# A change to a kernel

A Trainium2 kernel in raw Bass. Each change is traced through the code before it is run; then its result is given, and at the end why.

## The inputs

From the reference program:

~~~python
D_MODEL = 1024
BATCH = 1
SEQ = 512
DEPTH = 2
HEAD_DIM = 64
N_GROUP_HEADS = 4
GROUP_WIDTH = N_GROUP_HEADS * HEAD_DIM
MIX_WIDTH = 4 * GROUP_WIDTH
MLA_Q_RANK = 256
MLA_KV_RANK = 128
MLA_NOPE = 64
MLA_ROPE = 32
MLA_V = 64
SWA_KV_HEADS = 2
SWA_WINDOW = 128
IDX_HEADS = 8
IDX_DIM = 32
DSA_TOPK = 256
FOX_HEADS = 4
D_FF = 4 * D_MODEL
ROPE_THETA = 10000.0
Q_BLOCK = 128
EPS = 1e-6
IN_SPLITS = (
    MLA_Q_RANK, MLA_KV_RANK, MLA_ROPE,
    GROUP_WIDTH, SWA_KV_HEADS * HEAD_DIM, SWA_KV_HEADS * HEAD_DIM,
    GROUP_WIDTH, GROUP_WIDTH, GROUP_WIDTH, IDX_HEADS * IDX_DIM, IDX_DIM, IDX_HEADS,
    GROUP_WIDTH, GROUP_WIDTH, GROUP_WIDTH, FOX_HEADS,
)
IN_WIDTH = sum(IN_SPLITS)
DEPTH_2 = 1
HEADS_PER_GROUP = 8
ATTN_GROUPS = ((128, 1), (512, 4), (2048, 16))
N_GROUPS = len(ATTN_GROUPS)
N_ATTN_HEADS = N_GROUPS * HEADS_PER_GROUP
ATTN_WIDTH = HEADS_PER_GROUP * HEAD_DIM
QKV_WIDTH = N_GROUPS * 3 * ATTN_WIDTH
BLOCK = 128
POOL_WINDOWS = (2, 4, 8, 16)
def setup_inputs(seed=0):
    out = dict(first_inputs(seed))
    for name, value in second_inputs(seed + 1).items():
        if name != "x":
            out[name + "_2"] = value
    return out
def setup_inputs(seed=0):
    import zlib
    import numpy as np
    out = dict(_drawn_inputs(seed))
    spreads = {}
    factors = {'mla_q_norm': 8.0,
     'mla_kv_norm': 6.039,
     'swa_sinks': 8.0,
     'fox_b_f': 2.867,
     'norm_g_2': 3.683,
     'b_ada_2': 8.0,
     'pool_scale_2': 3.308}
    for name, (base, spread) in spreads.items():
        noise = np.random.default_rng([zlib.crc32(name.encode()), seed]).standard_normal(out[name].shape)
        drawn = base * np.exp(spread * noise) if base else spread * noise
        out[name] = __import__('jax').numpy.asarray(drawn.astype(out[name].dtype))
    for name, factor in factors.items():
        out[name] = (out[name] * factor).astype(out[name].dtype)
    return out
~~~

## The kernel

This version passes the check below. Parts that the changes do not touch are left out, as marked.

~~~python
from contextlib import ExitStack
import math
import numpy as np
import concourse.bass as bass
from concourse import mybir
F32 = mybir.dt.float32
F32R = mybir.dt.float32r
BF16 = mybir.dt.bfloat16
ALU = mybir.AluOpType
ACT = mybir.ActivationFunctionType
AX = mybir.AxisListType
P = 128
D_MODEL = 1024
SEQ = 512
DEPTH = 2
TT = SEQ // P
KT = D_MODEL // P
D_FF = 4 * D_MODEL
EPS = 1e-6
TOP_K = 128
HEADS = 4
HD = 64
MLA_ROPE = 32
MLA_QK = 96
ROUNDS = TOP_K // 8
FOX_K = HD + 2
NEG = -1e30
# ... lines 28 to 38 left out
HALF_K = KT // 2
RAW_SLOTS = 4
SPLIT_SLOTS = 2
# ... lines 42 to 45 left out
FFN_JOB = OUT_JOB + 2
FFN_GROUPS = 4
# ... lines 48 to 64 left out
    at, pt = qk_units(0), {}
# ... lines 66 to 79 left out
SM_EXP = 0
LAYER_SM = SM_EXP + 2 * TT
# ... lines 82 to 85 left out
    half = dim // 2
# ... lines 87 to 93 left out
    before = np.where(j > i, 0.0, NEG)
# ... lines 95 to 99 left out
B2_H = 8
B2_HEADS = B2_H * len(B2_WINDOW)
STRIDE = 4
NUM_BUCKETS = 32
SKEW = 3 * P
# ... lines 105 to 109 left out
COL_Z = 3 * 3 * D_ATTN
COL_U = COL_Z + D_ATTN
# ... lines 112 to 128 stand in the diff
assert TOTAL_PIECES % RAW_SLOTS == 0
def unit2(job):
    return UNIT0 + TT * job + TT * max(0, job - BRANCH if job < OUT2 else 2)
def piece2(job):
    return PIECE0 + 2 * job
# ... lines 134 to 136 left out
    return [(g, m, 2 * a, 2, 2 if m else 1) for m in range(TT) for a in range(2)]
# ... lines 138 to 145 stand in the diff
    hot = np.zeros((NUM_BUCKETS + 1, 3, SKEW), np.float32)
    for g, (win, dil) in enumerate(B2_WINDOW):
        step = dil if g < 2 else STRIDE
# ... lines 149 to 168 left out
FIRST_GROUP_PIECE = 2 * FFN_JOB
# ... lines 170 to 176 left out
UNITS_CREDIT, PAIR_CREDIT, IDX_CREDIT = TT, 2, 4
class Steps:
    def __init__(self, eng, sem):
        self.eng, self.sem, self.n = eng, sem, 0
    def done(self, ins):
        self.n += 1
        ins.then_inc(self.sem, 1)
        self.eng.wait_ge(self.sem, self.n)
# ... lines 185 to 187 left out
class Room:
    def __init__(self, nc, at):
        self.nc, self.at = nc, at
    def place(self, name, shape, dt=F32):
        t = self.nc.alloc_sbuf_tensor_at(name, shape, dt, offset=self.at)
        self.at += -(-(2 if dt == BF16 else 4) * math.prod(shape[1:]) // 32) * 32
        return t
def build(nc, A, out):
    ctx = ExitStack()
    with ctx:
        def sem(name):
            return ctx.enter_context(nc.semaphore(name))
        c_rope64 = nc.inline_tensor(rope_tables(HD), "rope64_table")
        c_rope32 = nc.inline_tensor(rope_tables(MLA_ROPE), "rope32_table")
        c_mask = nc.inline_tensor(mask_tables(), "mask_table")
# ... lines 203 to 208 stand in the diff
        raw = base.place("raw", [P, RAW_SLOTS, HALF_K, 512])
        w_hi = base.place("w_hi", [P, SPLIT_SLOTS, HALF_K, 512], F32R)
        w_lo = base.place("w_lo", [P, SPLIT_SLOTS, HALF_K, 512], F32R)
        masks = base.place("masks", [P, 5 * P])
        window, causal, upto = masks[:, 0:2 * P], masks[:, P:2 * P], masks[:, 2 * P:3 * P]
        ones, ident = masks[:, 3 * P:4 * P], masks[:, 4 * P:5 * P]
# ... lines 215 to 219 left out
        sumsq, var, std = (base.place(n, [P, TT]) for n in ("sumsq", "var", "std"))
        rstd, newton, inv_square = (base.place(n, [P, TT]) for n in ("rstd", "newton", "inv_square"))
# ... lines 222 to 227 stand in the diff
        hT_at = base.at
        room = Room(nc, hT_at)
        h_hi, h_lo = room.place("h_hi", [P, KT, SEQ], F32R), room.place("h_lo", [P, KT, SEQ], F32R)
        free_at = room.at
        room = Room(nc, hT_at)
# ... lines 233 to 236 left out
        room = Room(nc, free_at)
# ... lines 238 to 241 left out
        early = Room(nc, room.at)
        cqT, ckvT = early.place("cqT", [P, 2, SEQ]), early.place("ckvT", [P, SEQ])
        rows_v = room.place("rows_v", [P, TT, 512])
# ... lines 245 to 251 stand in the diff
        qiT, kiT = room.place("qiT", [P, 2, SEQ]), room.place("kiT", [P, SEQ])
# ... lines 253 to 260 left out
        room = Room(nc, xn_at)
# ... lines 262 to 280 stand in the diff
        sum_a, sum_b = room.place("sum_a", [P, TT, PACK]), room.place("sum_b", [P, TT, PACK])
        last_at = max(last_at, room.at)
        room = Room(nc, stage_at)
        at_hi, at_lo = room.place("at_hi", [P, 4, SEQ], F32R), room.place("at_lo", [P, 4, SEQ], F32R)
        pt_hi, pt_lo = room.place("pt_hi", [P, 4, SEQ], F32R), room.place("pt_lo", [P, 4, SEQ], F32R)
# ... lines 286 to 297 stand in the diff
        best, part_a, part_b = (room.place(n, [P, TT, B2_H]) for n in ("best", "part_a", "part_b"))
        G = ctx.enter_context(nc.psum_tensor("G", [P, 4, 512], F32))
        S = ctx.enter_context(nc.psum_tensor("S", [P, 4, 512], F32))
# ... lines 301 to 304 left out
        high_ready, low_ready = sem("high_ready"), sem("low_ready")
        pieces_asked = sem("pieces_asked")
        half_used = sem("half_used")
        bank_filled, bank_drained = sem("bank_filled"), sem("bank_drained")
        tr_filled, tr_drained = sem("tr_filled"), sem("tr_drained")
# ... lines 310 to 312 left out
        small_filled, small_drained = sem("small_filled"), sem("small_drained")
# ... lines 314 to 316 left out
        sumsq_ready, var_ready, std_ready, xn_ready, rstd_ready = (
# ... lines 318 to 321 left out
        mix_split = sem("mix_split")
        idx_rows_ready, gate_abs_ready, gate_exp_ready, log_f_ready = (
            sem(n) for n in ("idx_rows_ready", "gate_abs_ready", "gate_exp_ready", "log_f_ready"))
# ... lines 325 to 333 stand in the diff
        combine_max, combine_exp = sem("combine_max"), sem("combine_exp")
        pack_ready, pack_saved, pack_loaded = sem("pack_ready"), sem("pack_saved"), sem("pack_loaded")
        z_rows_ready, sigma_ready, pooled_ready = sem("z_rows_ready"), sem("sigma_ready"), sem("pooled_ready")
# ... lines 337 to 345 stand in the diff
                c0 = {Z_JOB: COL_Z, U_JOB: COL_U, ZP_JOB: COL_ZP, GATE_JOBS: COL_GA, GATE_JOBS + 1: COL_GA + 512,
                      GATE_JOBS + 2: COL_GP, GATE_JOBS + 3: COL_GP + 512}[job]
                w, k0 = A["w_in_2"], half * HALF_K
            elif job < OUT2:
                w, c0, k0 = A["w_pool_br_2"] if half else A["w_attn_br_2"], 512 * (job - BRANCH), 0
            else:
                w, c0, k0 = A["w_out_2"], 512 * (job - OUT2), half * HALF_K
            return w[0, k0 * P:(k0 + HALF_K) * P, c0:c0 + 512].rearrange("(k p) n -> p k n", p=P)
# ... lines 354 to 365 stand in the diff
                (gate_row[:], A["b_ada_2"][0:1, 2 * D_MODEL:3 * D_MODEL].broadcast_to([P, D_MODEL])),
                (pool_gain[:], column(A["pool_scale_2"][0, :])),
# ... lines 368 to 391 stand in the diff
                    sp.wait_ge(pack_saved, 16)
                    sp.dma_start(sum_b[:], merge_dram.rearrange("(t p) c -> p t c", p=P)).then_inc(pack_loaded, 16)
                if job == ZP_JOB:
                    sp.wait_ge(z_rows_ready, 1)
                    sp.dma_start(pool_w[:], A["pool_w_2"][0].rearrange("g c e -> c g e")).then_inc(pool_w_loaded, 16)
            for t in range(TT):
                sp.wait_ge(out_ready, t + 1)
                sp.dma_start(out[0, P * t:P * t + P, :], X[:, t, :]).then_inc(out_saved, 16)
            sp.wait_ge(out_saved, 16 * TT)
# ... lines 401 to 404 left out
        def second_scalar(act, split_high, square_sums, square_roots):
            def ahead(job, half):
                c = 2 * (job + 1) + half
                s = c % RAW_SLOTS
                act.wait_ge(raw_loaded[s], DEPTH * LAYER_LOADS[s] + 16 * (c // RAW_SLOTS + 1))
                if half:
                    act.wait_ge(bank_filled, unit2(job + 1))
                elif BRANCH <= job < OUT2:
                    act.wait_ge(bank_filled, unit2(job) + TT)
                else:
                    act.wait_ge(half_used, DEPTH * LAYER_JOBS + job + 1 - (2 if job >= OUT2 else 0))
                act.activation(w_hi[:, c % SPLIT_SLOTS], raw[:, c % RAW_SLOTS], ACT.Copy).then_inc(high_ready, 1)
            def columns_out(job, place, func=ACT.Copy, scale=1.0):
# ... lines 418 to 442 stand in the diff
                if k >= 2:
                    act.wait_ge(tr_drained, TR2_NORM + k - 1 + PAIR_CREDIT)
                act.activation(h_full[:, k % 2, :], S[:, k % 4, :], ACT.Identity, scale=mod[:, KT + k:KT + k + 1],
                               bias=mod[:, k:k + 1]).then_inc(full_ready, 1)
            for gn, g in enumerate(B2_GROUPS):
# ... lines 448 to 455 stand in the diff
                    it = item_base(g) + i
                    act.wait_ge(neg2_ready, it + 1)
                    for e in range(2):
                        part = own(g, by_tile(g, prob2[:, it % 2, e, :]), blocks)
                        for n in range(tiles):
                            h = 2 * (tile0 + n) + e
                            ins = act.activation(part[:, n, :], part[:, n, :], ACT.Exp,
                                                 bias=head_neg[:, g, m, h:h + 1],
                                                 accum_out=head_sum[:, g, m, h:h + 1])
# ... lines 465 to 489 left out
            for job in range(BRANCH, OUT2 + 1):
                ahead(job, 0)
# ... lines 492 to 506 stand in the diff
                dve.wait_ge(std_ready, root_no + 1)
# ... lines 508 to 540 stand in the diff
                dve.tensor_tensor(h_lo[:, k, :], h_full[:, k % 2, :], h_hi[:, k, :].bitcast(F32),
                                  ALU.subtract).then_inc(tr_drained, 1)
            def row_maxima(g, i):
                it = item_base(g) + i
                _, m, tile0, tiles, blocks = ITEMS2[g][i]
# ... lines 546 to 582 left out
            def combine(no, m_a, d_a, m_b, d_b, last):
# ... lines 584 to 602 left out
                for t in range(TT):
# ... lines 604 to 609 stand in the diff
                n = len(ITEMS2[g])
# ... lines 611 to 686 left out
            for j in range(2):
                for t in range(TT):
# ... lines 689 to 691 left out
                    dve.tensor_tensor(tmp, G[:, t, :], gate_row[:, at], ALU.mult).then_inc(bank_drained, 1)
                    dve.wait_ge(bank_drained, unit2(OUT2 + j) + t + 1 + UNITS_CREDIT)
# ... lines 694 to 736 stand in the diff
                pe.wait_ge(score_drained, SC0 + it + 1)
                q = slice(m, None, STRIDE) if g else slice(P * m, P * m + P)
# ... lines 739 to 771 left out
            for gn, g in enumerate(B2_GROUPS):
                all_drained(QKV + 3 * gn)
# ... lines 774 to 782 stand in the diff
# ... lines 783 to 857 left out
        def _(sp):
            def cols(w, l, half, c0, c1, k0=0):
                rows = slice((k0 + half * HALF_K) * P, (k0 + (half + 1) * HALF_K) * P)
# ... lines 861 to 864 left out
            for t in range(TT):
                sp.dma_start(X[:, t, :], A["x"][0, P * t:P * t + P, :]).then_inc(x_loaded, 16)
# ... lines 867 to 873 stand in the diff
# ... lines 874 to 884 left out
                    if c == 1:
                        sp.wait_ge(tr_drained, l * LAYER_TR + PAIR_CREDIT)
                        for dst, src in (
# ... lines 888 to 891 left out
                            (sinks[:], A["swa_sinks"][bass.ds(l, 1), :].broadcast_to([P, HEADS])),
# ... lines 893 to 904 stand in the diff
                        n0, kh = 512 * (job % 2), slice(half * HALF_K, (half + 1) * HALF_K)
# ... lines 906 to 908 left out
                        else:
# ... lines 910 to 915 stand in the diff
# ... lines 916 to 925 left out
            def scale_probs(i, done):
                pool.wait_ge(inv_ready, done + (i + 1))
# ... lines 928 to 934 stand in the diff
# ... lines 935 to 945 left out
        def _(act):
# ... lines 947 to 953 left out
            def square_sums(rows, tile_added=None):
                for t in range(TT):
                    if tile_added:
                        tile_added(t)
                    ins = act.activation(rows[:, t, :], X[:, t, :], ACT.Square, accum_out=sumsq[:, t:t + 1])
                ins.then_inc(sumsq_ready, 1)
            def square_roots(root_no):
                act.wait_ge(var_ready, root_no + 1)
                act.activation(std[:], var[:], ACT.Sqrt).then_inc(std_ready, 1)
            def high_T(gain, tr, first=0, end=KT):
                for k in range(first, end):
                    act.wait_ge(tr_filled, tr + (k + 1))
                    scale = 1.0 if gain is None else gain[:, k:k + 1]
                    act.activation(h_hi[:, k, :], S[:, k % 4, :], ACT.Copy, scale=scale).then_inc(hi_ready, 1)
            act.wait_ge(slots_cleared, 1)
            for c in range(2):
# ... lines 970 to 976 stand in the diff
                    c = 2 * (job + 1) + half
                    s = c % RAW_SLOTS
                    upto = loads_upto(c) if job + 1 < FFN_JOB else LOADS_TO_GROUPS[s] + 16
                    split_high(c, l * LAYER_LOADS[s] + upto, jobs + (job + 1))
# ... lines 981 to 1120 left out
        def _(dve):
# ... lines 1122 to 1139 left out
            def normal_rows(norm_no, root_no, rows):
                inverse_norms(norm_no, root_no)
                for t in range(TT):
                    ins = dve.tensor_scalar(rows[:, t, :], X[:, t, :], rstd[:, t:t + 1], None, ALU.mult)
                return ins
# ... lines 1145 to 1162 left out
            dve.wait_ge(x_loaded, 16 * TT)
# ... lines 1164 to 1170 stand in the diff
                    dve.wait_ge(bank_drained, unit + (TT * (job + 1) + UNITS_CREDIT))
                dve.wait_ge(params_loaded, l * 96 + 96)
# ... lines 1173 to 1178 stand in the diff
                dve.tensor_copy(k_idx4[:].rearrange("p t (c d) -> p t c d", c=4), key).then_inc(idx_rows_ready, 1)
# ... lines 1180 to 1304 left out
                for i in range(NI + 2):
# ... lines 1306 to 1318 left out
                    if i == ROUNDS:
                        mark(3)
                        dve.engine_nop().then_inc(heads_ready, 1)
                for k in range(KT):
# ... lines 1323 to 1330 stand in the diff
                        dve.scalar_tensor_tensor(dst, G[:, t, :], factor, dst, ALU.mult, ALU.add).then_inc(bank_drained, 1)
# ... lines 1332 to 1334 left out
                low_T(gain2, l * HI_PER_LAYER + 2 * KT, HALF_K, KT)
# ... lines 1336 to 1344 stand in the diff
                        step.done(dve.tensor_tensor(square[:], relu[:, n % 2, :], relu[:, n % 2, :], ALU.mult))
                        step.done(dve.tensor_copy(u_hi[:, n, :], square[:]))
                        dve.tensor_tensor(u_lo[:, n, :], square[:], u_hi[:, n, :].bitcast(F32),
                                          ALU.subtract).then_inc(hidden_split, 1)
# ... lines 1349 to 1356 stand in the diff
            def three(dst, a_hi, a_lo, b_hi, b_lo, first, last):
                pe.matmul(dst, a_hi, b_hi, start=first, stop=False)
                pe.matmul(dst, a_hi, b_lo, start=False, stop=False)
                return pe.matmul(dst, a_lo, b_hi, start=False, stop=last)
            def product(unit, number, operands, n=512, inputs_ready=None, between=None):
                for half in range(2):
                    if inputs_ready:
                        inputs_ready(half)
                    pe.wait_ge(low_ready, number + (half + 1 + RAW_SLOTS))
                    for t in range(TT):
                        if half == 0:
                            pe.wait_ge(bank_drained, unit + (t + 1))
                        for kk in range(HALF_K):
                            ins = three(G[:, t, 0:n], *operands(t, half * HALF_K + kk, half, kk),
                                        half == 0 and kk == 0, half == 1 and kk == HALF_K - 1)
                        if half:
                            ins.then_inc(bank_filled, 1)
                    if half == 0:
                        ins.then_inc(half_used, 1)
                        if between:
                            between()
# ... lines 1378 to 1380 left out
            def in_columns(hi, lo):
                return lambda t, k, s, kk: (w_hi[:, s, kk, P * t:P * t + P], w_lo[:, s, kk, P * t:P * t + P],
                                            hi[:, k, :], lo[:, k, :])
            def turn_unit(tr, bank, parts):
                pe.wait_ge(tr_drained, tr + 1)
                turn(bank, parts)
# ... lines 1387 to 1393 left out
            def turn_rows(tr, rows_of, first=0, end=KT):
                for k in range(first, end):
                    pe.wait_ge(tr_drained, tr + (max(k - 3, 0) + PAIR_CREDIT))
# ... lines 1397 to 1403 stand in the diff
                    n = PROJ_N[job]
                    product(unit + TT * job, number + 2 * job, in_rows(h_hi, h_lo, n), n, inputs_ready)
                pe.wait_ge(bank_drained, unit + (UNITS_CREDIT + 1 - TT))
                turn_rows(tr + TR_NORM1, x_columns, 0, HALF_K)
# ... lines 1408 to 1413 stand in the diff
                    turn_unit(tr + (TR_IDX + n), S[:, 2 + (TR_IDX + n) % 2, :],
# ... lines 1415 to 1562 left out
    arrays, ins, outs = {}, {}, []
# ... lines 1564 to 1566 left out
        ins[name] = nc.dram_tensor(f"in_{name}_dram", a.shape, _mybir.dt.from_np(a.dtype), kind="ExternalInput").ap()
# ... lines 1568 to 1574 left out
~~~

## The check

Each version is built for the chip and then run in the instruction-level simulator with its race detector on. The run must end, and the outputs must be finite and agree with the reference within bounds. A version can fail by a data race, a semaphore race, a deadlock, NaN or inf, wrong values, a read of memory that it has not written, or a refusal by the build. The simulator fills memory that was never written with NaN and refuses most reads of bytes that still belong to an earlier tile.

## Change 1, to the kernel above

~~~diff
--- before.py
+++ after.py
@@ -112,17 +112,17 @@
 COL_ZP = COL_U + 512
 COL_GA = COL_ZP + 512
 COL_GP = COL_GA + D_MODEL
-ADA = 0
-QKV = 6
-Z_JOB, U_JOB, ZP_JOB = 15, 16, 17
-GATE_JOBS = 18
-BRANCH = 22
-OUT2 = 24
+QKV = 0
+Z_JOB, U_JOB, ZP_JOB = 9, 10, 11
+GATE_JOBS = 12
+BRANCH = 16
+OUT2 = 18
+ADA_TILES = KT // FFN_GROUPS
+ADA_PARTS = 3 * ADA_TILES
 UNIT0 = DEPTH * LAYER_UNITS
 PIECE0 = DEPTH * LAYER_PIECES
 TR0 = DEPTH * LAYER_TR
-SM2_BIAS = DEPTH * LAYER_SM
-SM2_POOL = SM2_BIAS + B2_HEADS
+SM2_POOL = DEPTH * LAYER_SM
 SC0 = DEPTH * LAYER_SC
 OV0 = DEPTH * LAYER_OV
 TOTAL_PIECES = PIECE0 + 2 * (OUT2 + 2)
@@ -138,8 +138,7 @@
 ITEMS2 = {g: items2(g) for g in B2_GROUPS}
 def item_base(g):
     return sum(len(ITEMS2[x]) for x in B2_GROUPS[:B2_GROUPS.index(g)])
-TR2_MOD = TR0
-TR2_NORM = TR2_MOD + 4
+TR2_NORM = TR0
 TR2_ATT = TR2_NORM + KT
 TR2_Z = TR2_ATT + 2 * sum(len(x) for x in ITEMS2.values())
 def bucket_tables():
@@ -203,6 +202,7 @@
         c_hot = nc.inline_tensor(bucket_tables(), "bucket_table")
         c_count = nc.inline_tensor(count_table(), "count_table")
         skew_dram = nc.dram_tensor("skew_scratch", [B2_HEADS, P, SKEW], F32, kind="Internal").ap()
+        line_dram = nc.dram_tensor("line_scratch", [B2_HEADS, SKEW], F32, kind="Internal").ap()
         merge_dram = nc.dram_tensor("merge_scratch", [SEQ, PACK], F32, kind="Internal").ap()
         base = Room(nc, -(-nc.sbuf_base // 64) * 64)
         X = base.place("X", [P, TT, D_MODEL])
@@ -222,6 +222,7 @@
         m_sumsq, m_var, m_std, m_rstd, m_newton = (
             base.place(n, [P, 2 * TT]) for n in ("m_sumsq", "m_var", "m_std", "m_rstd", "m_newton"))
         top8 = base.place("top8", [P, 8])
+        c_col = base.place("c_col", [P, KT])
         neg_max = base.place("neg_max", [P, 2, 2])
         row_sum, sink_term = base.place("row_sum", [P, 4, 2]), base.place("sink_term", [P, 4, 2])
         inv_sum = base.place("inv_sum", [P, 4, 2])
@@ -245,7 +246,11 @@
         assert early.at <= room.at
         fox_q, fox_k = (room.place(n, [P, TT, HEADS, FOX_K]) for n in ("fox_q", "fox_k"))
         mla_q, mla_k = (room.place(n, [P, TT, HEADS, MLA_QK]) for n in ("mla_q", "mla_k"))
+        early = Room(nc, room.at - 4 * TT * HEADS * MLA_QK)
+        hot, line = early.place("hot", [P, 3, SKEW]), early.place("line", [P, 3, SKEW])
+        rel_row = early.place("rel_row", [P, B2_HEADS])
         mla_v = room.place("mla_v", [P, TT, HEADS * HD])
+        assert early.at <= room.at
         dead_at = room.at
         w_uq, w_ukv = room.place("w_uq", [P, 2, HEADS * MLA_QK]), room.place("w_ukv", [P, HEADS * 2 * HD])
         k_idx4 = room.place("k_idx4", [P, TT, 4 * 32])
@@ -262,19 +267,17 @@
         junk = room.place("junk", [P, TT, D_MODEL])
         u_hi, u_lo = room.place("u_hi", [P, KT, SEQ], F32R), room.place("u_lo", [P, KT, SEQ], F32R)
         relu, square = room.place("relu", [P, 2, SEQ]), room.place("square", [P, SEQ])
+        ada_sum = room.place("ada_sum", [P, 3 * D_MODEL])
+        ada_end = room.at
+        w_ada = Room(nc, free_at).place("w_ada", [P, ADA_TILES, 3 * D_MODEL])
         room = Room(nc, free_at)
         xn2 = room.place("xn2", [P, TT, D_MODEL])
-        cb_hi, cb_lo = room.place("cb_hi", [P, KT, P], F32R), room.place("cb_lo", [P, KT, P], F32R)
+        room = Room(nc, room.at + 8 * D_MODEL)
         h_full = room.place("h_full", [P, 2, SEQ])
-        hot = room.place("hot", [P, 3, SKEW])
-        stage_at = room.at
-        stage = room.place("stage", [P, B2_HEADS, SKEW])
-        rel_wide = room.place("rel_wide", [P, B2_HEADS, P])
         last_at = room.at
         room = Room(nc, free_at)
         qkv = room.place("qkv", [P, 16, SEQ])
-        assert room.at <= stage_at
-        room = Room(nc, stage_at)
+        stage_at = room.at
         bias_far = room.place("bias_far", [P, 2, B2_H, P])
         bias_near = room.place("bias_near", [P, B2_H, 2 * P])
         prob2, probT2 = room.place("prob2", [P, 2, 2, SEQ]), room.place("probT2", [P, 2, 2, SEQ])
@@ -286,12 +289,13 @@
         win = room.place("win", [P, 3, PAD + SEQ])
         pool_w = room.place("pool_w", [P, 4, P])
         assert room.at <= last_at
+        assert ada_end <= last_at
         room = Room(nc, last_at)
         gate_row, gain_row = room.place("gate_row", [P, D_MODEL]), room.place("gain_row", [P, D_MODEL])
-        rel_row = room.place("rel_row", [P, B2_HEADS])
         mod_b, mod = room.place("mod_b", [P, 2 * KT]), room.place("mod", [P, 2 * KT])
-        norm_col, c_col, pool_gain = (
-            room.place(n, [P, k]) for n, k in (("norm_col", KT), ("c_col", KT), ("pool_gain", 4)))
+        norm_col, pool_gain = room.place("norm_col", [P, KT]), room.place("pool_gain", [P, 4])
+        halves = room.place("halves", [P, 2, 2, TT])
+        var2, root2, rstd2, newton2 = (room.place(n, [P, 2, TT]) for n in ("var2", "root2", "rstd2", "newton2"))
         inv_count = room.place("inv_count", [P, len(POOL_WINDOWS), PAD])
         head_max, head_neg, head_sum = (
             room.place(n, [P, 3, TT, B2_H]) for n in ("head_max", "head_neg", "head_sum"))
@@ -325,9 +329,13 @@
         heads_ready = sem("heads_ready")
         rel_used, neg_max_ready, hidden_split = sem("rel_used"), sem("neg_max_ready"), sem("hidden_split")
         dve_step = sem("dve_step")
-        b2_loaded, gain2_loaded, c_ready = sem("b2_loaded"), sem("gain2_loaded"), sem("c_ready")
-        rel_ready, skew_saved, bias_loaded = (
-            sem(n) for n in ("rel_ready", "skew_saved", "bias_loaded"))
+        b2_loaded, gain2_loaded = sem("b2_loaded"), sem("gain2_loaded")
+        rel_ready, line_filled, line_ready, line_saved = (
+            sem(n) for n in ("rel_ready", "line_filled", "line_ready", "line_saved"))
+        skew_saved, bias_loaded = sem("skew_saved"), sem("bias_loaded")
+        c_loaded, ada_loaded, ada_free, ada_ready = (sem(n) for n in ("c_loaded", "ada_loaded", "ada_free", "ada_ready"))
+        mod_filled, mod_taken, scaled_ready = sem("mod_filled"), sem("mod_taken"), sem("scaled_ready")
+        half_squared, xn2_ready = sem("half_squared"), sem("xn2_ready")
         x_scaled, hot_loaded, pool_w_loaded = sem("x_scaled"), sem("hot_loaded"), sem("pool_w_loaded")
         mod_ready, full_ready, neg2_ready, prob2_ready = (
             sem(n) for n in ("mod_ready", "full_ready", "neg2_ready", "prob2_ready"))
@@ -337,9 +345,7 @@
         split_ready, out_ready, out_saved = sem("split_ready"), sem("out_ready"), sem("out_saved")
         block = ctx.enter_context(nc.Block())
         def weights2(job, half):
-            if job < QKV:
-                w, c0, k0 = A["w_ada_2"], 512 * job, half * HALF_K
-            elif job < Z_JOB:
+            if job < Z_JOB:
                 g, s = B2_GROUPS[(job - QKV) // 3], (job - QKV) % 3
                 w, c0, k0 = A["w_in_2"], COL_QKV + (3 * g + s) * D_ATTN, half * HALF_K
             elif job < BRANCH:
@@ -354,12 +360,10 @@
         def skewed(h0, heads, first, width):
             return bass.AP(tensor=skew_dram.tensor, offset=h0 * P * SKEW + P - 1 + first,
                            ap=[[SKEW - 1, P], [P * SKEW, heads], [1, width]])
-        def second_loads(sp):
+        def second_params(sp):
             sp.wait_ge(tr_drained, TR0 + PAIR_CREDIT)
             column = lambda v: v.rearrange("(k p) -> p k", p=P)
             for dst, src in (
-                (c_col[:], column(A["c_2"][0, :])),
-                (rel_row[0:NUM_BUCKETS, :], A["rel_bias_2"]),
                 (gain_row[:], A["final_norm"].unsqueeze(0).broadcast_to([P, D_MODEL])),
                 (norm_col[:], column(A["norm_g_2"][0, :])),
                 (mod_b[:], column(A["b_ada_2"][0, 0:2 * D_MODEL])),
@@ -368,24 +372,20 @@
                 (inv_count[:], c_count[:, :, :]),
             ):
                 sp.dma_start(dst, src, allow_slow_non_contiguous=True).then_inc(b2_loaded, 16)
+        def second_loads(sp):
             for job in range(OUT2 + 2):
                 for half in range(2):
                     c = 2 * job + half
                     sp.wait_ge(low_ready, PIECE0 + c + 1)
                     sp.dma_start(raw[:, c % RAW_SLOTS], weights2(job, half)).then_inc(raw_loaded[c % RAW_SLOTS], 16)
-                if job == 1:
-                    sp.wait_ge(bank_drained, UNIT0 + UNITS_CREDIT)
-                    sp.dma_start(hot[0:NUM_BUCKETS + 1], c_hot[:, :, :]).then_inc(hot_loaded, 16)
                 if job == QKV:
-                    sp.wait_ge(small_drained, SM2_BIAS + B2_HEADS + PAIR_CREDIT)
-                    sp.dma_start(skew_dram.rearrange("h p u -> p h u"), stage[:]).then_inc(skew_saved, 16)
+                    sp.wait_ge(xn2_ready, TT)
+                    for g in (1, 2):
+                        sp.dma_start(bias_far[:, g - 1], skewed(g * B2_H, B2_H, P, P)).then_inc(bias_loaded, 16)
+                    sp.dma_start(bias_near[:], skewed(0, B2_H, 0, 2 * P)).then_inc(bias_loaded, 16)
                     sp.wait_ge(x_scaled, 1)
                     sp.dma_start(gain_row[:], A["final_g_2"].unsqueeze(0).broadcast_to([P, D_MODEL])
                                  ).then_inc(gain2_loaded, 16)
-                    sp.wait_ge(skew_saved, 16)
-                    for g in (1, 2):
-                        sp.dma_start(bias_far[:, g - 1], skewed(g * B2_H, B2_H, P, P)).then_inc(bias_loaded, 16)
-                    sp.dma_start(bias_near[:], skewed(0, B2_H, 0, 2 * P)).then_inc(bias_loaded, 16)
                 if job == QKV + 7:
                     sp.wait_ge(pack_ready, 1)
                     sp.dma_start(merge_dram.rearrange("(p m) c -> p m c", m=STRIDE), sum_a[:]).then_inc(pack_saved, 16)
@@ -418,25 +418,18 @@
                 for t in range(TT):
                     act.wait_ge(bank_filled, unit2(job) + t + 1)
                     act.activation(qkv[:, place + t, :], G[:, t, :], func, scale=scale).then_inc(bank_drained, 1)
-            def bias_rows(job):
-                for h in range(4 * job, 4 * job + 4):
-                    act.wait_ge(small_filled, SM2_BIAS + h + 1)
-                    act.activation(stage[:, h, :], S[:, h % 2, 0:SKEW], ACT.Copy).then_inc(small_drained, 1)
-            square_sums(xn2, lambda t: act.wait_ge(bank_drained, UNIT0 + t + 1))
-            square_roots(DEPTH)
-            ahead(ADA, 0)
-            ahead(ADA, 1)
-            bias_rows(0)
-            ahead(ADA + 1, 0)
-            act.wait_ge(x_scaled, 1)
-            square_sums(xn2)
-            square_roots(DEPTH + 1)
-            ahead(ADA + 1, 1)
-            bias_rows(1)
-            for job in range(2, QKV):
-                ahead(job, 0)
-                ahead(job, 1)
-                bias_rows(job)
+            for half in range(2):
+                at = slice(512 * half, 512 * half + 512)
+                for t in range(TT):
+                    act.wait_ge(scaled_ready, TT * half + t + 1)
+                    for n, rows in enumerate((xn2, X)):
+                        k = 2 * (TT * half + t) + n
+                        if k >= 2:
+                            act.wait_ge(half_squared, k - 1)
+                        act.activation(h_full[:, n, :], rows[:, t, at], ACT.Square,
+                                       accum_out=halves[:, half, n, t:t + 1]).then_inc(half_squared, 1)
+            act.wait_ge(var_ready, DEPTH + 1)
+            act.activation(root2[:], var2[:], ACT.Sqrt).then_inc(std_ready, 1)
             act.wait_ge(mod_ready, 1)
             for k in range(KT):
                 act.wait_ge(tr_filled, TR2_NORM + k + 1)
@@ -448,8 +441,6 @@
                 for s in range(3):
                     job = QKV + 3 * gn + s
                     ahead(job, 0)
-                    if gn == 0 and s == 0:
-                        act.wait_ge(skew_saved, 16)
                     columns_out(job, 4 * s)
                     ahead(job, 1)
                 for i, (_, m, tile0, tiles, blocks) in enumerate(ITEMS2[g]):
@@ -492,15 +483,8 @@
                 ahead(job, 1)
             act.wait_ge(x_scaled, 2)
             square_sums(xn2)
-            square_roots(DEPTH + 2)
+            square_roots(DEPTH + 1)
         def second_vector(dve, step, root, normal_rows):
-            dve.wait_ge(b2_loaded, 8 * 16)
-            wide = c_col[:].unsqueeze(2).broadcast_to([P, KT, P])
-            step.done(dve.tensor_copy(cb_hi[:], wide))
-            dve.tensor_tensor(cb_lo[:], wide, cb_hi[:].bitcast(F32), ALU.subtract).then_inc(c_ready, 1)
-            step.done(dve.memset(rel_row[NUM_BUCKETS:NUM_BUCKETS + 1, :], NEG))
-            dve.tensor_copy(rel_wide[0:NUM_BUCKETS + 1], rel_row[0:NUM_BUCKETS + 1, :].unsqueeze(2).broadcast_to(
-                [NUM_BUCKETS + 1, B2_HEADS, P])).then_inc(rel_ready, 1)
             def scaled_rows(norm_no, root_no):
                 dve.wait_ge(sumsq_ready, norm_no + 1)
                 dve.tensor_scalar(var[:], sumsq[:], 1.0 / D_MODEL, EPS, ALU.mult, ALU.add).then_inc(var_ready, 1)
@@ -508,33 +492,26 @@
                 root(var[:], std[:], rstd[:], newton[:])
                 for t in range(TT):
                     yield dve.scalar_tensor_tensor(X[:, t, :], X[:, t, :], rstd[:, t:t + 1], gain_row[:], ALU.mult, ALU.mult)
-            def take_modulation(job):
-                dve.wait_ge(bank_filled, unit2(job) + TT)
-                if job < 4:
-                    if job >= 2:
-                        dve.wait_ge(tr_filled, TR2_MOD + job - 1)
-                    ins = dve.tensor_copy(h_full[:, job % 2, :], G[:, job, :])
-                else:
-                    at = slice(512 * (job - 4), 512 * (job - 3))
-                    ins = dve.tensor_tensor(gate_row[:, at], G[:, job - 4, :], gate_row[:, at], ALU.add)
-                ins.then_inc(bank_drained, TT)
-            def modulation_columns(job):
-                at = slice(4 * job, 4 * job + 4)
-                dve.wait_ge(tr_filled, TR2_MOD + job + 1)
-                dve.tensor_tensor(mod[:, at], S[:, 2 + job % 2, 0::P], mod_b[:, at], ALU.add).then_inc(tr_drained, 1)
-            for ins in scaled_rows(2 * DEPTH, DEPTH):
-                pass
-            ins.then_inc(x_scaled, 1)
-            dve.wait_ge(x_scaled, 1)
-            take_modulation(0)
-            normal_rows(2 * DEPTH + 1, DEPTH + 1, xn2).then_inc(xn_ready, 1)
-            for job in range(1, QKV):
-                take_modulation(job)
-                if job <= 4:
-                    modulation_columns(job - 1)
-            dve.wait_ge(tr_drained, TR2_NORM + PAIR_CREDIT)
+            dve.wait_ge(half_squared, 4 * TT)
+            total = newton2[:]
+            step.done(dve.tensor_tensor(total, halves[:, 0], halves[:, 1], ALU.add))
+            dve.tensor_scalar(var2[:, 1, :], total[:, 1, :], 1.0 / D_MODEL, EPS, ALU.mult, ALU.add)
+            step.done(dve.tensor_scalar(var2[:, 0, :], total[:, 0, :], 1.0 / D_MODEL, None, ALU.mult))
+            step.done(dve.scalar_tensor_tensor(var2[:, 0, :], var2[:, 1, :], EPS, var2[:, 0, :], ALU.mult, ALU.add))
+            dve.engine_nop().then_inc(var_ready, 1)
+            dve.wait_ge(mod_filled, 1)
+            step.done(dve.tensor_tensor(mod[:], S[:, 3, 0:2 * KT], mod_b[:], ALU.add))
             dve.scalar_tensor_tensor(mod[:, KT:2 * KT], mod[:, KT:2 * KT], 1.0, norm_col[:], ALU.add,
                                      ALU.mult).then_inc(mod_ready, 1)
+            dve.wait_ge(std_ready, DEPTH + 1)
+            root(var2[:], root2[:], rstd2[:], newton2[:])
+            for t in range(TT):
+                dve.tensor_scalar(xn2[:, t, :], xn2[:, t, :], rstd2[:, 0, t:t + 1], None, ALU.mult).then_inc(xn2_ready, 1)
+                if t == 0:
+                    for n in range(2):
+                        at = slice(512 * n, 512 * n + 512)
+                        ins = dve.tensor_tensor(gate_row[:, at], S[:, 1 + n, :], gate_row[:, at], ALU.add)
+                    ins.then_inc(mod_taken, 1)
             for k in range(KT):
                 dve.wait_ge(full_ready, k + 1)
                 step.done(dve.tensor_copy(h_hi[:, k, :], h_full[:, k % 2, :]))
@@ -604,6 +581,9 @@
                     dst = qkv[:, 12 + t, :] if last else sum_a[:, t, ov]
                     ins = dve.tensor_tensor(dst, sum_a[:, t, ov], sum_b[:, t, ov], ALU.add)
                 return ins
+            for t in range(TT):
+                ins = dve.scalar_tensor_tensor(X[:, t, :], X[:, t, :], rstd2[:, 1, t:t + 1], gain_row[:], ALU.mult, ALU.mult)
+            ins.then_inc(x_scaled, 1)
             dve.wait_ge(bias_loaded, 3 * 16)
             for gn, g in enumerate(B2_GROUPS):
                 row_maxima(g, 0)
@@ -694,43 +674,31 @@
                     step.done(dve.tensor_tensor(X[:, t, at], X[:, t, at], tmp, ALU.add))
             dve.engine_nop().then_inc(x_scaled, 1)
             dve.wait_ge(gain2_loaded, 16)
-            for ins in scaled_rows(2 * DEPTH + 2, DEPTH + 2):
+            for ins in scaled_rows(2 * DEPTH, DEPTH + 1):
                 ins.then_inc(out_ready, 1)
         def second_tensor(pe, three, product, in_rows, in_columns, turn_rows, turn_unit):
             def all_drained(job):
                 pe.wait_ge(bank_drained, unit2(job) + UNITS_CREDIT)
             def every_fourth(hi, lo):
                 return lambda t, k, s, kk: (hi[:, k, t::STRIDE], lo[:, k, t::STRIDE], w_hi[:, s, kk, :], w_lo[:, s, kk, :])
-            pe.wait_ge(c_ready, 1)
-            all_drained(ADA)
-            for job in range(QKV):
-                if job >= 4:
-                    all_drained(job - 3)
-                for half in range(2):
-                    pe.wait_ge(low_ready, piece2(job) + half + 1 + RAW_SLOTS)
-                    for kk in range(HALF_K):
-                        k = half * HALF_K + kk
-                        ins = three(G[:, job % 4, :], cb_hi[:, k, :], cb_lo[:, k, :], w_hi[:, half, kk, :],
-                                    w_lo[:, half, kk, :], k == 0, k == KT - 1)
-                    if half:
-                        ins.then_inc(bank_filled, TT)
-                    else:
-                        ins.then_inc(half_used, 1)
-                if job == 0:
-                    pe.wait_ge(hot_loaded, 16)
-                    pe.wait_ge(rel_ready, 1)
-                for h in range(4 * job, 4 * job + 4):
-                    pe.wait_ge(small_drained, SM2_BIAS + h + 1)
-                    pe.matmul(S[:, h % 2, 0:SKEW], rel_wide[0:NUM_BUCKETS + 1, h, :], hot[0:NUM_BUCKETS + 1, h // B2_H, :],
-                              start=True, stop=True).then_inc(small_filled, 1)
-                if 1 <= job <= 4:
-                    all_drained(job)
-                    turn_unit(TR2_MOD + job - 1, S[:, 2 + (job - 1) % 2, :],
-                              lambda t: h_full[:, (job - 1) % 2, P * t:P * t + P])
-            pe.wait_ge(xn_ready, 1)
-            pe.wait_ge(small_drained, SM2_BIAS + B2_HEADS + PAIR_CREDIT)
-            turn_rows(TR2_NORM, lambda k, t: xn2[:, t, P * k:P * k + P])
-            pe.wait_ge(tr_drained, TR2_NORM + KT + PAIR_CREDIT)
+            pe.wait_ge(ada_ready, 1)
+            for k in range(2 * KT):
+                pe.matmul(S[:, 3, k:k + 1], ada_sum[:, P * k:P * k + P], ones[:, 0:1], start=True, stop=True)
+            for n in range(2):
+                at = slice(2 * D_MODEL + 512 * n, 2 * D_MODEL + 512 * n + 512)
+                ins = pe.matmul(S[:, 1 + n, :], ones, ada_sum[:, at], start=True, stop=True)
+            ins.then_inc(mod_filled, 1)
+            pe.wait_ge(tr_drained, TR2_NORM + PAIR_CREDIT)
+            pe.wait_ge(mod_ready, 1)
+            for t in range(TT):
+                pe.wait_ge(xn2_ready, t + 1)
+                for k in range(HALF_K):
+                    if t == 0 and k == 1:
+                        pe.wait_ge(mod_taken, 1)
+                    ins = pe.transpose(S[:, k, P * t:P * t + P], xn2[:, t, P * k:P * k + P], ident)
+                    if t == TT - 1:
+                        ins.then_inc(tr_filled, 1)
+            turn_rows(TR2_NORM, lambda k, t: xn2[:, t, P * k:P * k + P], HALF_K, KT)
             def give_scores(g, i):
                 it = item_base(g) + i
                 _, m, tile0, tiles, blocks = ITEMS2[g][i]
@@ -774,9 +742,9 @@
                 for s in range(3):
                     job = QKV + 3 * gn + s
                     rows = every_fourth(h_hi, h_lo) if g else in_rows(h_hi, h_lo)
-                    product(unit2(job), piece2(job), rows if s == 2 else in_columns(h_hi, h_lo))
+                    ready = (lambda half: pe.wait_ge(tr_drained, TR2_NORM + HALF_K * (half + 1) + PAIR_CREDIT)) if job == QKV else None
+                    product(unit2(job), piece2(job), rows if s == 2 else in_columns(h_hi, h_lo), inputs_ready=ready)
                 all_drained(QKV + 3 * gn + 3)
-                pe.wait_ge(small_drained, SM2_BIAS + B2_HEADS + PAIR_CREDIT)
                 n = len(ITEMS2[g])
                 give_scores(g, 0)
                 for i in range(n):
@@ -867,7 +835,7 @@
             sp.dma_start(masks[:], c_mask[:, :]).then_inc(const_loaded, 16)
             sp.dma_start(rope64[:], c_rope64[:, :, :, :]).then_inc(const_loaded, 16)
             sp.dma_start(rope32[:], c_rope32[:, :, :, :]).then_inc(const_loaded, 16)
-            with sp.Fori(0, DEPTH) as l:
+            for l in range(DEPTH):
                 number = l * LAYER_PIECES
                 for c in range(FIRST_GROUP_PIECE):
                     job, half, slot = c // 2, c % 2, c % RAW_SLOTS
@@ -893,12 +861,24 @@
                             (gate_bias[:], A["fox_b_f"][bass.ds(l, 1), :].broadcast_to([P, HEADS])),
                         ):
                             sp.dma_start(dst, src, allow_slow_non_contiguous=True).then_inc(params_loaded, 16)
+                    if c == 3 and l == 0:
+                        sp.dma_start(hot[0:NUM_BUCKETS + 1], c_hot[:, :, :]).then_inc(hot_loaded, 16)
+                        sp.dma_start(rel_row[0:NUM_BUCKETS, :], A["rel_bias_2"]).then_inc(hot_loaded, 16)
+                        sp.dma_start(c_col[:], A["c_2"][0, :].rearrange("(k p) -> p k", p=P),
+                                     allow_slow_non_contiguous=True).then_inc(c_loaded, 16)
+                    if c == 6 and l == 0:
+                        sp.wait_ge(line_ready, 1)
+                        sp.dma_start(line_dram.rearrange("(g h) u -> h g u", h=B2_H), line[0:B2_H]).then_inc(line_saved, 16)
+                    if c == FIRST_GROUP_PIECE - 1 and l == 0:
+                        sp.wait_ge(line_saved, 16)
+                        sp.dma_start(skew_dram, line_dram.unsqueeze(1).broadcast_to([B2_HEADS, P, SKEW])
+                                     ).then_inc(skew_saved, 16)
                     if c == 7:
                         sp.dma_start(w_uq[:], A["mla_w_uq"][bass.ds(l, 1), :, :].rearrange("l (k p) n -> p (l k) n", p=P)
                                      ).then_inc(mla_w_loaded, 16)
                         sp.dma_start(w_ukv[:], A["mla_w_ukv"][bass.ds(l, 1), :, :].rearrange("l p n -> p (l n)")
                                      ).then_inc(mla_w_loaded, 16)
-                with sp.Fori(0, FFN_GROUPS) as g:
+                def group_loads(g):
                     for c in range(2 * GROUP_JOBS):
                         job, half, slot = c // 2, c % 2, c % RAW_SLOTS
                         slot_free(number + (g * (2 * GROUP_JOBS) + (FIRST_GROUP_PIECE + c + 1)))
@@ -910,6 +890,19 @@
                             src = A["w_down"].rearrange("l (g k p) n -> l g p k n", p=P, g=FFN_GROUPS)[
                                 bass.ds(l, 1), bass.ds(g, 1), :, kh, n0:n0 + 512].rearrange("l g p k n -> p (l g k) n")
                         sp.dma_start(raw[:, slot], src).then_inc(raw_loaded[slot], 16)
+                        if c == 4 and l == DEPTH - 1:
+                            sp.wait_ge(ada_free, g + 1)
+                            rows = slice(ADA_TILES * g * P, ADA_TILES * (g + 1) * P)
+                            sp.dma_start(w_ada[:], A["w_ada_2"][0, rows, :].rearrange("(k p) n -> p k n", p=P)
+                                         ).then_inc(ada_loaded, 16)
+                if l == DEPTH - 1:
+                    for g in range(FFN_GROUPS):
+                        group_loads(g)
+                        if g == 0:
+                            second_params(sp)
+                else:
+                    with sp.Fori(0, FFN_GROUPS) as g:
+                        group_loads(g)
             second_loads(sp)
         @block.gpsimd
         def _(pool):
@@ -928,7 +921,7 @@
                 part = prob[:, i % 2, :, 0:P * len(key_tiles(i))]
                 inverse = inv_sum[:, i % 4, :].unsqueeze(2).broadcast_to([P, 2, part.shape[2]])
                 pool.tensor_tensor(part, part, inverse, ALU.mult).then_inc(prob_scaled, 1)
-            with pool.Fori(0, DEPTH) as l:
+            for l in range(DEPTH):
                 number = l * LAYER_PIECES
                 for c in range(2 * OUT_JOB + 2):
                     split_low(number + c, c)
@@ -970,7 +963,7 @@
                 act.wait_ge(raw_loaded[c], 16)
                 act.activation(w_hi[:, c], raw[:, c], ACT.Copy).then_inc(high_ready, 1)
             act.wait_ge(x_loaded, 16 * TT)
-            with act.Fori(0, DEPTH) as l:
+            for l in range(DEPTH):
                 unit, tr, small, jobs = l * LAYER_UNITS, l * LAYER_TR, l * LAYER_SM, l * LAYER_JOBS
                 item0, turns = l * NI, l * LAYER_TURNS
                 def ahead(job, half):
@@ -1164,7 +1157,7 @@
             dve.wait_ge(const_loaded, 48)
             dve.tensor_copy(ident_few[:], ident)
             dve.tensor_copy(window_few[:], window)
-            with dve.Fori(0, DEPTH) as l:
+            for l in range(DEPTH):
                 unit, tr, small, item0 = l * LAYER_UNITS, l * LAYER_TR, l * LAYER_SM, l * NI
                 turns, evens = l * LAYER_TURNS, l * HALF_TURNS
                 def stored(job):
@@ -1173,6 +1166,10 @@
                 low_T(gain1, l * HI_PER_LAYER)
                 inverse_norms(l * 2, l)
                 dve.engine_nop().then_inc(rstd_ready, 1)
+                if l == 0:
+                    dve.memset(rel_row[NUM_BUCKETS:NUM_BUCKETS + 1, :], NEG).then_inc(rel_ready, 1)
+                    dve.wait_ge(line_filled, 1)
+                    dve.tensor_copy(line[0:B2_H], S[0:B2_H, 0:3, 0:SKEW]).then_inc(line_ready, 1)
                 stored(JOB_IDX)
                 rotate(lambda t: rows_idx[:, t, 0:288].rearrange("p (h d) -> p h d", h=9), rope32, 9, 16)
                 key = rows_idx[:, :, 256:288].unsqueeze(2).broadcast_to([P, TT, 4, 32])
@@ -1323,8 +1320,8 @@
                     dve.wait_ge(hi_ready, l * HI_PER_LAYER + (KT + k + 1))
                     dve.tensor_tensor(h_lo[:, k, :], mixed("ABCD"[k // 2], k % 2), h_hi[:, k, :].bitcast(F32),
                                       ALU.subtract).then_inc(mix_split, 1)
-                def add_to_x(first_unit, col, scale=None):
-                    for t in range(TT):
+                def add_to_x(first_unit, col, scale=None, tiles=range(TT)):
+                    for t in tiles:
                         dve.wait_ge(bank_filled, first_unit + (t + 1))
                         dst = X[:, t, 512 * col:512 * col + 512]
                         factor = 1.0 if scale is None else scale[:, t:t + 1]
@@ -1336,9 +1333,10 @@
                 step.done(mean_squares(l * 2 + 1))
                 step.done(dve.reciprocal(inv_square[:], var[:]))
                 step.restart()
-                with dve.Fori(0, FFN_GROUPS) as g:
+                def group(g):
                     unit_g = unit + g * (TT * GROUP_JOBS)
                     hidden = l * LAYER_HIDDEN + g * HIDDEN_UNITS
+                    last = l == DEPTH - 1
                     for n in range(HIDDEN_UNITS):
                         dve.wait_ge(bank_drained, unit_g + (TT * FFN_JOB + n + 1 + UNITS_CREDIT))
                         dve.wait_ge(hidden_split, hidden + (n + PAIR_CREDIT))
@@ -1349,8 +1347,38 @@
                     for j in range(2):
                         first = unit_g + TT * (FFN_JOB + 2 + j)
                         dve.wait_ge(bank_drained, first + UNITS_CREDIT)
-                        add_to_x(first, j, inv_square)
+                        for t in range(TT):
+                            if last:
+                                add_modulation(g, TT * j + t)
+                            add_to_x(first, j, inv_square, [t])
+                            if last and g == FFN_GROUPS - 1:
+                                if t == 0 and j == 0:
+                                    dve.wait_ge(b2_loaded, 6 * 16)
+                                dve.wait_ge(bank_drained, first + (t + 1 + UNITS_CREDIT))
+                                at = slice(512 * j, 512 * j + 512)
+                                dve.tensor_tensor(xn2[:, t, at], X[:, t, at], gain_row[:, at], ALU.mult
+                                                  ).then_inc(scaled_ready, 1)
                     step.restart()
+                def add_modulation(g, n):
+                    if n == 0:
+                        dve.wait_ge(ada_loaded, 16 * (g + 1))
+                    if n >= ADA_PARTS:
+                        return
+                    tile, at = n // 3, slice(D_MODEL * (n % 3), D_MODEL * (n % 3) + D_MODEL)
+                    k = ADA_TILES * g + tile
+                    step.done(dve.scalar_tensor_tensor(ada_sum[:, at], w_ada[:, tile, at], c_col[:, k:k + 1], ada_sum[:, at],
+                                                       ALU.mult, ALU.add))
+                    if n == ADA_PARTS - 1:
+                        dve.engine_nop().then_inc(ada_free if g < FFN_GROUPS - 1 else ada_ready, 1)
+                if l == DEPTH - 1:
+                    dve.wait_ge(c_loaded, 16)
+                    step.done(dve.memset(ada_sum[:], 0.0))
+                    dve.engine_nop().then_inc(ada_free, 1)
+                    for g in range(FFN_GROUPS):
+                        group(g)
+                else:
+                    with dve.Fori(0, FFN_GROUPS) as g:
+                        group(g)
             second_vector(dve, step, inverse_root, normal_rows)
         @block.tensor
         def _(pe):
@@ -1397,7 +1425,7 @@
                     turn(S[:, k % 4, :], lambda t: rows_of(k, t))
             pe.wait_ge(const_loaded, 48)
             pe.wait_ge(x_loaded, 16 * TT)
-            with pe.Fori(0, DEPTH) as l:
+            for l in range(DEPTH):
                 unit, tr, small, item0 = l * LAYER_UNITS, l * LAYER_TR, l * LAYER_SM, l * NI
                 number, turns, halves = l * LAYER_PIECES, l * LAYER_TURNS, l * HALF_TURNS
                 def project(job, inputs_ready=None):
@@ -1408,6 +1436,14 @@
                 pe.wait_ge(bank_drained, unit + UNITS_CREDIT)
                 turn_rows(tr + TR_NORM1, x_columns, HALF_K, KT)
                 project(JOB_IDX, lambda half: pe.wait_ge(tr_drained, tr + (TR_NORM1 + HALF_K * (half + 1) + PAIR_CREDIT)))
+                if l == 0:
+                    pe.wait_ge(hot_loaded, 32)
+                    pe.wait_ge(rel_ready, 1)
+                    for g in range(3):
+                        ins = pe.matmul(S[0:B2_H, g, 0:SKEW], rel_row[0:NUM_BUCKETS + 1, B2_H * g:B2_H * g + B2_H],
+                                        hot[0:NUM_BUCKETS + 1, g, :], start=True, stop=True)
+                    ins.then_inc(line_filled, 1)
+                    pe.wait_ge(line_ready, 1)
                 project(JOB_A)
                 pe.wait_ge(idx_rows_ready, l + 1)
                 for n in range(3):
~~~

### Trace

1. Diff by hunk.
- Constants: ADA jobs removed, QKV=0, OUT2=18; SM2_BIAS and TR2_MOD removed.
- Buffers: `line_dram`, `c_col`; `hot`, `line`, `rel_row` over `mla_k`/`mla_v`; `ada_sum`, `w_ada`; `stage`, `cb_*`, `rel_wide` removed; small `halves`, `var2` and the like.
- Semaphores: line, ada, mod, half and xn2 counters.
- SP: `second_params` split off, bias loads moved, line and skew DMAs moved into layer 0, `w_ada` loads in the last FFN.
- ACT: squares of `xn2` and X by halves, one root; the `skew_saved` wait removed.
- DVE: `add_modulation`, new norm, `line` copy.
- PE: line matmuls in S banks 0-2, ada column sums in S banks 1-3, transposes by t.
- Layer loops become Python loops.

2. Modulation sum. Memset of `ada_sum`, then `ada_free`=1; SP waits g+1, so g=0 passes. Six parts per group (ADA_PARTS=6), n=0..5 of eight; n=5 increments `ada_free` for g=0..2 (values 2, 3, 4) and `ada_ready` for g=3. The load for g=1 waits 2, so the previous parts have been read. `ada_loaded` is waited at 16(g+1), one DMA in flight at a time. This closes.

3. Is `xn2` written over `w_ada` while it is needed? Both start at `free_at`. Part n covers bytes 4096n to 4096n+4095. In group 3, j=0, `add_modulation` n=t runs with `step.done`, then `xn2[:, t, 0:512]` writes from 4096t. At t=3 part 3 is already read; parts 4 and 5 start at 16384, where `xn2` ends. This closes.

4. `h_full` lies at `free_at`+24576, the byte after `w_ada`. ACT writes it after the first `scaled_ready`, and PE reads `u_hi` for down job 1. `u_hi` is at `xn_at`+16384, and the line that sets `xn_at` is left out. Whether they overlap cannot be formed. The new `assert ada_end <= last_at` depends on the same value. Left open.

5. Norm arithmetic. With xg=X*gain, `var2[:,1]`=mean(X²)+EPS, and `var2[:,0]`=mean(xg²)+EPS*var2[:,1]. Scaling xg by its inverse root equals normalising X*rstd*gain with EPS. Row index n=0 is `xn2`, n=1 is X, matching `halves[:, half, n]`. There are 16 increments of `half_squared`; DVE waits 4*TT=16 before altering either buffer. ACT waits k-1 before reusing `h_full[:, n]`. Correct.

6. Norm counters. `sumsq_ready`: two per layer, then `scaled_rows(2*DEPTH, ...)`. `var_ready`: one per layer, then DEPTH+1 and DEPTH+2. They agree. `b2_loaded`: eight loads minus `c_col` and `rel_row` leave six; the wait is 6*16. It closes.

7. PSUM in the new norm. `mod_filled` rises after the matmuls into banks 3, 1 and 2. DVE reads bank 3, then `mod_ready`; banks 1 and 2 are read at t=0, then `mod_taken`. PE's t=0, k=0 uses bank 0, and k=1 waits `mod_taken`. ACT reads bank k only after the increment at t=3. PE's later writes for k=4..7 go through the `tr_drained` waits in `turn_rows`. Each bank's single-shot matmuls accumulate nothing, so the zero-region clear does no harm. Closed.

8. Line matmuls. `hot_loaded` gets two 16s and PE waits 32; `rel_row` row 32 comes from the memset with `rel_ready`. Output is 8x384 fp32 = 1536 bytes, one bank each. PE has waited for all norm-1 `tr_drained` in JOB_IDX; DVE reads after `line_filled`, PE continues after `line_ready`. Does DVE block PE? DVE finished `low_T` and `rstd_ready` first, so JOB_IDX can complete. SP's c=6 wait on `line_ready` needs only earlier pieces. No cycle.

9. Bytes of `line`: `hot` 4608, `line` 4608, `rel_row` 96, total 9312, within `mla_k` 6144 + `mla_v` 4096 = 10240. So `line` (4608..9215) lies under `mla_k` and `mla_v`. SP starts the DMA that reads it at c=6 with `line_saved`. The only wait is SP's own, at c=FIRST_GROUP_PIECE-1. The later writers of `mla_k` and `mla_v` in layer 0 stand in unchanged lines, which cannot name this new semaphore. What orders them after the read? At most the completion of a later SP load such as `w_uq`, waited through `mla_w_loaded`. The Trainium skill's DMA page says a later descriptor's completion on one queue of one engine implies that earlier ones finished reading.

10. Skew table. The writer: `sp.dma_start(skew_dram, line_dram.unsqueeze(1)...).then_inc(skew_saved, 16)` at the last pre-group piece. The reader: `sp.wait_ge(xn2_ready, TT)`, then `bias_far` and `bias_near` from `skewed(...)`, which is `skew_dram`. Who waits on `skew_saved`? The old `sp.wait_ge(skew_saved, 16)` is deleted, and ACT's `act.wait_ge(skew_saved, 16)` is deleted too. No new line waits on it. `xn2_ready` comes from DVE and carries no `skew_saved` edge. By contrast `line_saved` is waited before the skew DMA, and `pack_saved` before the merge reload.

11. Does something else close step 10? The DMA page gives completion semaphores as the ordering and says that the same queue is no substitute for a dependent DMA. It also says that a semaphore write is strongly ordered after earlier writes from that engine. Many later 16-engine `raw` loads are waited before `xn2_ready`, so on silicon the bytes very likely have landed. A happens-before check that gave those later DMAs no credit would see a DRAM write and a DRAM read with nothing between them. How finely the detector models DMA queues is not printed.

12. WAR for bias loads: `bias_far` at `free_at`+32768 may cover `u_hi`/`u_lo`; PE's reads ended before the `bank_filled` that DVE waited on ahead of `xn2_ready`. X is rescaled only after the halves' squares; `gain_row` reloads after `x_scaled` 1. Both close.

13. Ranking. First in program order is the `line` read against layer 0's writes into `mla_k`/`mla_v` (step 9); next the `skew_dram` read after an unawaited write (step 10). Both are memory accesses with no wait found on the earlier DMA's own semaphore, and both are softened by later DMAs on the same queue. Step 4 would also be a data race if the buffers overlap and nothing orders ACT's writes after PE's reads. Values and counters otherwise agree. The forecast is a data race, with a real chance of passing if queue order counts.

Verdict before the run: it fails with a data race (chance of passing: 40 in 100).

### Result

The version failed with a semaphore race.

~~~text
SemaphoreRace: The program ends on core 0 but no engine of the core is ordered after these semaphore increments. Wait for each on core 0 before the program ends (a plain Pool drain also waits for Pool's own DMAs):
  semaphore $156 skew_saved: SP (I-239) (incremented it to 16)
~~~

## Trying a fix

Step 10 found this: both waits on `skew_saved` went, so SP's one increment to 16, which the message labels I-239 on semaphore $156, is awaited nowhere. SP must wait for 16 before the `bias_far` and `bias_near` loads, which also orders their reads of `skew_dram`.

~~~diff
--- before.py
+++ after.py
@@ -381,4 +381,5 @@
                 if job == QKV:
                     sp.wait_ge(xn2_ready, TT)
+                    sp.wait_ge(skew_saved, 16)
                     for g in (1, 2):
                         sp.dma_start(bias_far[:, g - 1], skewed(g * B2_H, B2_H, P, P)).then_inc(bias_loaded, 16)
~~~

The skew DMA is issued once, in layer 0, long before `second_loads`, so a wait for 16 is reachable and adds no cycle. It orders SP after the only increment named and orders the table's write before its three reads. The other new counters have printed waits that reach their last values. What remains is the reuse of the bytes of `line` from step 9 and the placement of `h_full` from step 4; the message names neither. Chance of passing: 88 in 100.

The patched version passed the check.

The pass confirms that one SP wait for `skew_saved` at 16 satisfies the check; the patched version was not run on a chip. It cures the fault, ordering the `skew_dram` write before its three reads, and gives up no part of the change. Any SP point between the skew DMA and the bias loads would also do. The pass does not prove steps 4 and 9 on their own.

## Why change 1 failed

The deciding rule comes from the message: a DMA's semaphore increment needs an engine ordered after it by the end of the program. Before the change SP's own wait ahead of the bias loads met that rule and ordered the reads of the table; ACT's wait was a second one.

On a chip harm is unlikely (not run). The Trainium skill's DMA page makes a completion increment land only after every earlier write from that SDMA engine. Later 128-partition `raw` loads on SP's queue use all 16 engines and are waited for before `xn2_ready`. The same page still tells the author to wait explicitly, so what remained was accidental protection at best.

The trace in hindsight. Step 10 had the decisive line: "No new line waits on it." Step 13 then misfiled it. It ranked the consequence, a DRAM read after an unawaited write, and put the uncertain `line` read of step 9 first. It never asked whether an increment with no waiter is itself a fault. The printed lines held no wait on `skew_saved` after the change. A left-out line could still have held one, and the message shows that no engine was ordered after the increment.

Step 11 had the later waited `raw` loads in hand, and the result named no race on `skew_dram`; why the detector raised none is not shown.

Step 9's suspected second fault stands unchanged in the patched version, with no complaint. What orders the `mla_k` and `mla_v` writes after that read is not shown. Step 4's open overlap likewise passes there unchanged.

To carry over. When a change moves a DMA and deletes its waits, list each semaphore's increments against its remaining waits. Under this checker a DMA's increment that no engine is ordered after by the end is a semaphore race in itself, even if later traffic makes the data arrive.
